# Transformer layer: gated linear attention, pooling branch, routed mixture of experts

A Trainium2 kernel in Tile, and a series of changes to it. Each change is traced through the code, then its result is given.

The kernel takes 1,024 tokens of width 1,024 in eight tiles of 128, normalises and modulates them, and projects them with weights split into a high and a low float32r part. Gated linear attention and a pooling branch both write the tile `mix`, from which the output projection makes `x2_d`, while a router builds the token tables `idx` and `wtab`. The experts then run as units of one or more `Block`s: a gather by index fills one of the buffers `xbufs`, `rows()` transposes it, and `w1` and `w2`, with `gate` between them, multiply it by weights that `wslab` streams through the list `slabs` in ring order. A final loop handles blocks beyond the fixed capacities, and a tail normalises `x2_d` into `out`. Tile derives the waits between conflicting accesses from the order in which the code accesses each tile, and inside `tc.manual_schedule` the TensorE instructions keep code order.

## The inputs

The reference program's inputs, by name, type and shape:

~~~text
x: float32 [1, 1024, 1024]
c: float32 [1, 1024]
ctx: float32 [1, 256, 1024]
c_ctx: float32 [1024]
w_ada: float32 [1, 1024, 6144]
b_ada: float32 [1, 6144]
norm1_g: float32 [1, 1024]
w_in: float32 [1, 1024, 2080]
w_decay: float32 [1, 2, 16, 256]
b_decay: float32 [1, 2, 256]
gla_norm_g: float32 [1, 128]
w_pool: float32 [1, 4, 128, 128]
pool_scale: float32 [1, 512]
w_out: float32 [1, 1024, 1024]
norm2_g: float32 [1, 1024]
w_router_group: float32 [1, 1024, 4]
w_router_expert: float32 [1, 1024, 32]
w_expert_in: float32 [1, 32, 1024, 512]
w_expert_out: float32 [1, 32, 256, 1024]
final_norm_g: float32 [1024]
~~~

## The kernel

This version passes the check below. Parts that the changes do not touch are left out, as marked.

~~~python
import itertools
from contextlib import ExitStack
import concourse.bass as bass
import concourse.tile as tile
from concourse import mybir
from concourse.bass import ds
from concourse._compat import with_exitstack
F32 = mybir.dt.float32
F32R = mybir.dt.float32r
BF = mybir.dt.bfloat16
I32 = mybir.dt.int32
U32 = mybir.dt.uint32
AF = mybir.ActivationFunctionType
OP = mybir.AluOpType
AX = mybir.AxisListType
PSUM = bass.MemoryType.PSUM
DRAM = bass.MemoryType.DRAM
P = 128
D = 1024
NT = 8
NCT = 2
H = 4
E = 32
EPS = 1e-6
NX = 28
NS = 6
ND = E - NS
NP = NS // 2
N3 = 2
NQ = N3 + 4
NU = NP + NQ + ND - 2 * NQ - N3
CAPS = [64] * NS + [32] * 5 + [48] * 3 + [64] * 6 + [80] * 2 + [96] * 3 + [128] * 5 + [256] * 2
NDB = 2
C_B, C_A, C_1 = NS + N3, NS + N3 + NQ, NS + N3 + 2 * NQ
PLACES = [*range(NS), *range(NS + 1, NS + 2 * N3, 2), *range(NS, NS + 2 * N3, 2), *range(NS + 2 * N3, C_A),
          *range(C_1 - 1, C_A - 1, -1), *range(C_1, E)]
ORDER = [*range(NP), 9, 10, 11, 12, 5, 13, 6, 19, 14, 7, 15, 20, 16, 17, 8, 3, 18, 4]
N_W1 = 7
N_W2 = 2
NXB = 3
BIG = 1.0e6
O_ID, O_MF, O_MB, O_CF, O_CB, O_DM, O_LE = (128 * j for j in range(7))
O_IND = 896
O_S2 = 898
O_TRI = 900
O_IO = 1028
O_I8 = 1156
O_TOK = 1164
O_RK = 1165
O_CP = O_RK + E
O_X = O_CP + E
N_CST = O_X + NX
def constants():
# ... lines 54 to 56 left out
    c = np.zeros((P, N_CST), np.float32)
    half = P // 2
    c[:, O_ID:O_ID + P] = s == t
    c[:, O_MF:O_MF + P] = ((s <= t).astype(np.float32) - (s < half)) / 16.0
    c[:, O_MB:O_MB + P] = ((s >= t).astype(np.float32) - (s >= half)) / 16.0
    c[:, O_CF:O_CF + P] = (s > t) / 16.0
    c[:, O_CB:O_CB + P] = (s < t) / 16.0
# ... lines 64 to 66 left out
    c[:, O_TRI:O_TRI + P] = s < t
    c[:half, O_IND] = 1.0 / 16.0
    c[half:, O_IND + 1] = 1.0 / 16.0
    for j in range(4):
        c[32 * j, O_S2] = 1.0
# ... lines 72 to 78 left out
    for g, w in enumerate((2, 4, 8, 16)):
# ... lines 80 to 85 left out
        inv[g] = 1.0 / (cnt[0][:, None] * cnt[1][None, :]).astype(np.float32)
    return c, inv.reshape(4, 1024)
def row_bcast(ap_row, n, parts=P):
    return bass.AP(tensor=ap_row.tensor, offset=ap_row.offset, ap=[[0, parts], [1, n]])
@with_exitstack
def hybrid_layer(ctx, tc, x, c, ctx_in, c_ctx, w_ada, b_ada, norm1_g, w_in, w_decay, b_decay, gla_norm_g,
                 w_pool, pool_scale, w_out, norm2_g, w_rg, w_re, w_e_in, w_e_out, final_g, cst_d, inv_d, out):
    nc = tc.nc
    ve, sc, gp, te, sy = nc.vector, nc.scalar, nc.gpsimd, nc.tensor, nc.sync
    x = x[0]
    ctx_in = ctx_in[0]
    w_ada = w_ada[0]
    b_ada = b_ada[0]
    w_in = w_in[0]
    w_out = w_out[0]
    w_e_in = w_e_in[0]
    w_e_out = w_e_out[0]
    out = out[0]
    const = ctx.enter_context(tc.tile_pool(name="const", bufs=1))
    dram = ctx.enter_context(tc.tile_pool(name="scratch", bufs=1, space=DRAM))
    kvb_d = [dram.tile([P, 1280], F32, name=f"kvb_d{i}") for i in range(NT)]
    g_d = [dram.tile([P, 512], F32, name=f"g_d{i}") for i in range(NT)]
    mod_d = dram.tile([4096], F32, name="mod_d")
    h2_d = dram.tile([D, D], F32, name="h2_d")
    x2_d = dram.tile([D, D], F32, name="x2_d")
    tab_d = dram.tile([P, NX, 4], I32, name="tab_d")
    ident = const.tile([P, P], F32, name="ident")
    mhalf = const.tile([P, 8], F32, name="mhalf")
    phe = ExitStack()
    early = phe.enter_context(tc.tile_pool(name="early", bufs=1, side="right"))
    cse = early.tile([P, O_TRI - O_MF], F32, name="cse")
# ... lines 117 to 122 left out
    rowp = phr.enter_context(tc.tile_pool(name="rowp", bufs=1, side="right"))
    xp = phx.enter_context(tc.tile_pool(name="xp", bufs=4, side="right"))
    cc = xp.tile([16, P], F32, name="cc", bufs=1)
    vec = xp.tile([28, P], F32, name="vec", bufs=1)
    cT = early.tile([P, 8, 32], F32, name="cT")
    Acol = early.tile([P, 2, 8], F32, name="Acol")
    Scol = early.tile([P, 2, 8], F32, name="Scol")
    vcol = early.tile([P, 28], F32, name="vcol")
    n1col, pscol, shcol, sccol = vcol[:, 0:8], vcol[:, 8:12], vcol[:, 12:20], vcol[:, 20:28]
    sel2 = early.tile([P, 2], F32, name="sel2")
    gnb = early.tile([P, P], F32, name="gnb")
    sc.dma_start(cc[0:8], c.rearrange("b (k p) -> (b k) p", p=P))
    sc.dma_start(cc[8:16], c_ctx.rearrange("(k p) -> k p", p=P))
    gp.dma_start(vec[0:8], norm1_g.rearrange("b (k p) -> (b k) p", p=P))
    gp.dma_start(vec[8:12], pool_scale.rearrange("b (k p) -> (b k) p", p=P))
    gp.dma_start(vec[12:28], b_ada[0:2048].rearrange("(k p) -> k p", p=P))
    gp.memset(mhalf, -0.5)
    gp.memset(cT, 0.0)
    def rms_rstd(dst, ss, n, width):
        ve.tensor_scalar(dst, ss, 1.0 / width, EPS, op0=OP.mult, op1=OP.add)
        gp.tensor_tensor(dst, dst, mhalf[:, :n], OP.pow)
    def split(hi, lo, src, en=ve):
        sc.activation(hi, src, AF.Copy)
        en.tensor_tensor(lo, src, hi.bitcast(F32), OP.subtract)
    ps = ctx.enter_context(tc.tile_pool(name="ps", bufs=1, space=PSUM))
    turn = {}
    def bank(*banks):
        turn[banks] = (turn.get(banks, -1) + 1) % len(banks)
        b = banks[turn[banks]]
        return ps.tile([P, 512], F32, name=f"bank{b}", tag=f"bank{b}")
    def row_vec(pool, name, src):
        t = pool.tile([8, P], F32, name=name)
        sy.dma_start(t, src.rearrange("(k n) -> k n", n=P))
        return t
    def spread(dst, vec, k0):
        for j in range(4):
            te.matmul(dst[:, j * P:(j + 1) * P], lhsT=ident[0:8, k0 + j:k0 + j + 1].to_broadcast([8, P]), rhs=vec,
                      start=True, stop=True)
    mixp = ExitStack()
    mp = mixp.enter_context(tc.tile_pool(name="mixp", bufs=1))
    mix = mp.tile([P, NT, 8, P], F32, name="mix")
    flat = mix.rearrange("p i k n -> p (i k n)")
    pcol = [flat[:, (4 + g) * D:(5 + g) * D] for g in range(4)]
    ph1 = ExitStack()
    main = ph1.enter_context(tc.tile_pool(name="main", bufs=1))
    wst = main
    hall = main.tile([P, 8, 1280], F32, name="hall")
    def load_split(pool, cols, tag, kper=2, w=w_in, bufs=4):
        n = sum(b - a for a, b in cols)
        his, los = [], []
        def step(kk):
            raw = wst.tile([P, 1024], F32, name="wraw", tag="wraw", bufs=2)[:, 0:kper * n]
# ... lines 175 to 180 left out
            hi = pool.tile([P, kper, n], F32R, name=tag + "h", tag=tag + "h", bufs=bufs)
            lo = pool.tile([P, kper, n], F32R, name=tag + "l", tag=tag + "l", bufs=bufs)
            split(hi, lo, raw)
            for j in range(kper):
                his.append(hi[:, j])
                los.append(lo[:, j])
        return (his, los), [(lambda kk=kk: step(kk)) for kk in range(8 // kper)]
    def tile_split(i, en=ve):
        hh = wst.tile([P, 8, P], F32R, name="hh", bufs=2)
        hl = wst.tile([P, 8, P], F32R, name="hl", bufs=2)
        split(hh, hl, hall[:, :, i * P:(i + 1) * P], en)
        return hh, hl
    def tokproj(dst, hs, w, ks=range(8)):
        (ah, al), (bh, bl) = hs, w
        for k in ks:
            te.matmul(dst, lhsT=ah[:, k], rhs=bh[k], start=(k == 0), stop=False)
            te.matmul(dst, lhsT=ah[:, k], rhs=bl[k], start=False, stop=False)
            te.matmul(dst, lhsT=al[:, k], rhs=bh[k], start=False, stop=(k == 7))
    arow = [None]
    def ada_row(b, g, k):
        if k == 0:
            bg = rowp.tile([P, 256], F32, name="bg", bufs=1)
# ... lines 203 to 206 left out
        wt = rowp.tile([P, D], F32, name="wat", bufs=3)
# ... lines 208 to 214 left out
    with tc.tile_pool(name="pp", bufs=2) as pp, \
# ... lines 216 to 218 left out
        def x_load(i):
            xs = xts[i] = xp.tile([P, D], F32, name="xs")
            sy.dma_start(xs, x[i * P:(i + 1) * P] if i < NT else ctx_in[(i - NT) * P:(i - NT + 1) * P])
        rs = {}
        def x_sq(i):
            junk = xp.tile([P, D], BF, name="junk", bufs=1)
            ss = xp.tile([P, 1], F32, name="ss")
            sc.activation(junk, xts[i], AF.Square, accum_out=ss)
            rs[i] = xp.tile([P, 1], F32, name="rstd")
            rms_rstd(rs[i], ss, 1, float(D))
        def x_scale(i):
            ve.tensor_scalar(xts[i], xts[i], rs[i], None, op0=OP.mult)
# ... lines 231 to 243 left out
        def ada_load(kp):
            raw = wraw[kp] = wst.tile([P, 2, 512], F32, name="wraw", tag="wraw", bufs=2)
            sy.dma_start(raw, w_in[kp * 256:(kp + 1) * 256, 1568:2080].rearrange("(k p) n -> p k n", p=P))
            wa[kp] = []
            for kk in range(2):
                for s in range(2):
                    n = 4 * kp + 2 * kk + s
                    t = (rowp.tile([P, D], F32, name="wat", bufs=3) if n % 7 < 3 else
                         xp.tile([P, D], F32, name="wa", bufs=4)).rearrange("p (k n) -> p k n", n=256)
# ... lines 253 to 256 left out
        def ada_cols(kp):
            acc = bank(6)
            for kk in range(2):
                for s in range(2):
                    for j in range(4):
                        te.matmul(acc[32 * j:32 * j + 32, 256 * s:256 * s + 256], lhsT=cT[:, 4 * kk + j, :],
                                  rhs=wa[kp][2 * kk + s][:, j], start=(kk + s == 0), stop=(kk + s == 2))
            r = ada[kp] = xp.tile([P, 512], F32, name="adar", bufs=2)
            ve.tensor_copy(r, acc)
# ... lines 266 to 275 left out
        def wp_split(kp):
            hi = pp.tile([P, 2, 512], F32R, name="wph", bufs=4)
            lo = pp.tile([P, 2, 512], F32R, name="wpl", bufs=4)
            split(hi, lo, wraw[kp])
            for j in range(2):
                wph[2 * kp + j] = hi[:, j]
                wpl[2 * kp + j] = lo[:, j]
        def affine(en, k, lo, hi, t):
            en.tensor_scalar(hall[:, k, lo:hi], hall[:, k, lo:hi], Acol[:, t, k:k + 1], Scol[:, t, k:k + 1],
                             op0=OP.mult, op1=OP.add)
        ph_ = {}
        def prep(half, k, first=True):
            if first:
                affine(ve, k, half * 512, half * 512 + 512, 0)
            hh = pp.tile([P, 512], F32R, name="phh", bufs=3)
            hl = pp.tile([P, 512], F32R, name="phl", bufs=3)
            split(hh, hl, hall[:, k, half * 512:(half + 1) * 512])
            ph_[half, k] = hh, hl
        def pool_mm(acc, half, k, gs):
            hh, hl = ph_[half, k]
            for g in gs:
                cs = slice(g * P, (g + 1) * P)
                te.matmul(acc[g], lhsT=wph[k][:, cs], rhs=hh, start=(k == 0), stop=False)
                te.matmul(acc[g], lhsT=wpl[k][:, cs], rhs=hh, start=False, stop=False)
            for g in gs:
                cs = slice(g * P, (g + 1) * P)
                te.matmul(acc[g], lhsT=wph[k][:, cs], rhs=hl, start=False, stop=(k == 7))
        def pool_out(acc, half, gs):
            for g in gs:
                dst = pcol[g][:, half * 512:(half + 1) * 512]
                if g % 2:
                    ve.tensor_copy(dst, acc[g])
                else:
                    sc.activation(dst, acc[g], AF.Copy)
# ... lines 310 to 365 left out
        def row_step():
            n = next(rows_)
            ada_row(6 + n // 8, 2 + n // 8, n % 8)
# ... lines 369 to 413 left out
        gpool = phg.enter_context(tc.tile_pool(name="gp", bufs=2, side="right"))
# ... lines 415 to 427 left out
    def pool_group(g):
# ... lines 429 to 432 left out
        inv = kvw.tile([P, D], F32, name="inv")
# ... lines 434 to 469 left out
    kvw = phw.enter_context(tc.tile_pool(name="kvw", bufs=1))
    for g in range(4):
        pool_group(g)
    wdec = kvw.tile([33, H, 2, 64], F32, name="wdec")
# ... lines 474 to 477 left out
    aexts = [kvw.tile([P, 33], F32, name=f"aext{j}") for j in range(2)]
# ... lines 479 to 482 left out
    for i in range(NT):
# ... lines 484 to 486 left out
        gs = gpool.tile([P, 512], F32, name="gs")
# ... lines 488 to 497 left out
    smain = phs.enter_context(tc.tile_pool(name="smain", bufs=1, side="right"))
    St = smain.tile([P, 2, H, P], F32, name="St")
    wpg = smain.tile([P, 4, P], F32, name="wpg")
    rows = smain.tile([24, P], F32, name="rows")
# ... lines 502 to 505 left out
    X = smain.tile([P, NT + NCT, 3, H], F32, name="X")
    dS = smain.tile([P, NT + NCT, H, P], F32, name="dS")
    def hview(ap):
        return ap.rearrange("p (h r d) -> p h r d", h=H, r=2)
    def dir_bcast(ap):
        return ap.rearrange("p (h d) -> p h d", h=H)[:, :, None, :].to_broadcast([P, H, 2, 64])
    def state_step(lo, n, i, prev, last):
        q = slice(lo, lo + 64)
        nxt = St[q, n % 2]
        if not last:
            for h in range(H):
                ve.scalar_tensor_tensor(nxt[:, h], prev[:, h], X[q, i, 2, h:h + 1], dS[q, i, h],
                                        op0=OP.mult, op1=OP.add)
        if i < NT:
            ve.tensor_tensor(dS[q, i], prev, X[q, i, 0, :][:, :, None].to_broadcast([64, H, P]), OP.mult)
        return nxt
    with tc.tile_pool(name="kv", bufs=2) as kv:
# ... lines 523 to 525 left out
        def k_proj(n, ks):
            if ks[0] == 0:
                st[n] = dict(hs=tile_split(order[n]), pk=bank(2, 3))
            tokproj(st[n]["pk"][:, 0:288], st[n]["hs"], wka, ks)
        def v_proj(n, ks):
            if ks[0] == 0:
                st[n]["pv"] = bank(6, 4)
            tokproj(st[n]["pv"], st[n]["hs"], wv, ks)
        def decay_in(n):
            s = st[n]
            kvb = s["kvb"] = kv.tile([P, 1280], F32, name="kvb")
# ... lines 537 to 541 left out
            aT = s["aT"] = kv.tile([33, P], F32, name="aT")
            ve.tensor_copy(aT, pa[0:33, 0:P])
        def decay(n):
# ... lines 545 to 547 left out
            t1 = s["t1"] = kv.tile([P, 512], F32, name="t1")
            la = s["la"] = kv.tile([P, 512], F32, name="la")
# ... lines 550 to 589 left out
        def q_proj(i):
            hs = tile_split(i)
            pq = bank(2, 3)
            tokproj(pq[:, 0:256], hs, wq)
            sc.activation(hall[:, i, D:], pq[:, 0:256], AF.Copy, scale=0.125)
        def v_out(n):
            s = st[n]
            sc.activation(s["kvb"][:, 768:1280], s["pv"], AF.Copy)
            if order[n] < NT:
                sy.dma_start(kvb_d[order[n]], s["kvb"])
# ... lines 600 to 632 left out
    wop = ph1.enter_context(tc.tile_pool(name="wop", bufs=1))
# ... lines 634 to 638 left out
    rc = rp.enter_context(tc.tile_pool(name="rc", bufs=1))
    wr = rc.tile([P, 8, 36], F32, name="wr")
    sy.dma_start(wr[:, :, 0:4], w_rg[0].rearrange("(k p) n -> p k n", p=P))
    sy.dma_start(wr[:, :, 4:36], w_re[0].rearrange("(k p) n -> p k n", p=P))
    tri = rc.tile([P, P], BF, name="tri")
    ones = rc.tile([P, P], BF, name="ones")
    gp.dma_start(tri, cst_d[:, O_TRI:O_TRI + P])
    gp.memset(ones, 1.0)
    csl = rc.tile([P, N_CST - O_IO], F32, name="csl")
    sy.dma_start(csl, cst_d[:, O_IO:])
    iota, i8, tok0, places, caps, xnum = (csl[:, o - O_IO:o - O_IO + n] for o, n in
                                          ((O_IO, P), (O_I8, 8), (O_TOK, 1), (O_RK, E), (O_CP, E), (O_X, NX)))
    bias = rc.tile([P, 36], F32, name="bias")
    lga = rc.tile([P, NT, 36], F32, name="lga")
    ss0 = rc.tile([P, NT], F32, name="ss0")
    def logit_part(src):
        pt = bank(6, 4, 5)
        for j in range(4):
            te.transpose(pt[:, j * P:(j + 1) * P], src[:, j * P:(j + 1) * P], ident)
        return pt
    def logit_mm(b, xT):
        pl = bank(3)[:, 0:36]
        for j in range(4):
            te.matmul(pl, lhsT=xT[:, j], rhs=wr[:, 4 * b + j], start=(j == 0), stop=(j == 3))
        return pl
    def out_proj(i, w):
        hh = wst.tile([P, 8, P], F32R, name="hh", bufs=2)
        hl = wst.tile([P, 8, P], F32R, name="hl", bufs=2)
        src = mix[:, i]
        sc.activation(hh, src, AF.Copy)
        (gp if i and w is not wo else ve).tensor_tensor(hl, src, hh.bitcast(F32), OP.subtract)
        return bank(2) if w is wo else bank(0, 2), (hh, hl)
    with tc.tile_pool(name="qp", bufs=2) as qp:
        wbs = qp.tile([P, 36], F32, name="wbs", bufs=1)
        onef = qp.tile([P, P], F32, name="onef", bufs=1)
        gp.memset(onef, 1.0)
        def pool_mix(half):
            po = [bank(0, 1, 7, 6) for g in range(4)]
            for g in range(4):
                te.matmul(po[g], lhsT=wpg[:, g], rhs=pcol[g][:, half * 512:(half + 1) * 512], start=True, stop=True)
            for g in range(4):
                sc.activation(mix[:, 4 * half:4 * half + 4, 4 + g], po[g].rearrange("p (i n) -> p i n", i=4), AF.Copy,
                              scale=pscol[:, g:g + 1])
        def router_cols():
            pt = bank(6, 4, 5)
            te.transpose(pt[:, 0:24], rows, ident[:24, :24])
            col = qp.tile([P, 24], F32, name="col", bufs=1)
            ve.tensor_copy(col, pt[:, 0:24])
            ve.scalar_tensor_tensor(col[:, 8:16], col[:, 8:16], 1.0, col[:, 16:24], op0=OP.add, op1=OP.mult)
            wb = qp.tile([P, 8, 36], F32, name="wb", bufs=1)
            ve.tensor_tensor(wb, wr, col[:, 0:8][:, :, None].to_broadcast([P, 8, 36]), OP.mult)
            ve.tensor_tensor(wr, wr, col[:, 8:16][:, :, None].to_broadcast([P, 8, 36]), OP.mult)
            ve.tensor_reduce(wbs, wb.rearrange("p k n -> p n k"), AX.X, OP.add)
        def router_bias():
            pb = bank(6, 4, 5)
            te.matmul(pb[:, 0:36], lhsT=onef, rhs=wbs, start=True, stop=True)
            ve.tensor_copy(bias, pb[:, 0:36])
        at = {}
        def qk_rows(i):
            s = at[i] = {}
            kvb = hall[:, i, 0:D]
            sy.dma_start(kvb, kvb_d[i][:, 0:D])
            vb = qp.tile([P, 256], F32, name="vb", bufs=3)
            sy.dma_start(vb, kvb_d[i][:, D:])
            s["v"] = [kvb[:, 768:896], kvb[:, 896:1024], vb[:, 0:P], vb[:, P:]]
            s["g"] = qp.tile([P, 512], F32, name="gs2")
            sy.dma_start(s["g"], g_d[i])
            kb = s["kb"] = qp.tile([P, 512], F32, name="kb")
            qb = s["qb"] = kvb[:, 0:512]
            sc.activation(kb, qb, AF.Exp, scale=-1.0)
            sc.activation(qb, qb, AF.Exp)
            (ve if i < 2 else gp).tensor_tensor(hview(kb), hview(kb), dir_bcast(kvb[:, 512:768]), OP.mult)
            ve.tensor_tensor(hview(qb), hview(qb), dir_bcast(hall[:, i, D:]), OP.mult)
        def qk_T(i):
            s = at[i]
            s["q"] = qp.tile([P, 512], F32, name="qbT", bufs=3)
            s["k"] = qp.tile([P, 512], F32, name="kbT")
# ... lines 716 to 723 left out
        def scores(i):
# ... lines 725 to 730 left out
            am = s["a"] = qp.tile([P, H, P], F32, name="am", bufs=1)
# ... lines 732 to 734 left out
        def mix_heads(i):
# ... lines 736 to 741 left out
            og = s["o"] = qp.tile([P, H, P], F32, name="og", bufs=1)
            sc.activation(og.rearrange("p h t -> p (h t)"), po, AF.Square)
            ss = qp.tile([P, H], F32, name="oss")
# ... lines 745 to 748 left out
        def mix_out(i):
            pt = bank(6, 4, 5)
            for h in range(H):
                te.transpose(pt[:, h * P:(h + 1) * P], at[i]["o"][:, h], ident)
            sc.activation(mix[:, i, 0:4], pt.rearrange("p (h t) -> p h t", h=H), AF.Copy)
        def out0(i):
            ts_ = slice(i * P, (i + 1) * P)
            xr = qp.tile([P, 512], F32, name="xr")
            sy.dma_start(xr, x[ts_, 0:512])
            po, hs = out_proj(i, wo)
            tokproj(po, hs, wo)
            x2 = at[i]["x2"] = qp.tile([P, 512], F32, name="x2h")
            ve.tensor_tensor(x2, po, gta[:, 0:512], OP.mult)
            ve.tensor_tensor(x2, x2, xr, OP.add)
            sy.dma_start(x2_d[ts_, 0:512], x2)
            sc.activation(xr, x2, AF.Square, accum_out=ss0[:, i:i + 1])
        def logit0(i):
            pt = logit_part(at[i]["x2"])
            xT = qp.tile([P, 4, P], F32, name="xT")
            sc.activation(xT, pt.rearrange("p (j t) -> p j t", j=4), AF.Copy)
            at[i]["xT"] = xT
        def logit0_mm(i):
            sc.activation(lga[:, i], logit_mm(0, at[i]["xT"]), AF.Copy)
        with tc.manual_schedule(engines={mybir.EngineType.PE}):
            qk_rows(0)
            router_cols()
            for half in range(2):
                pool_mix(half)
            router_bias()
            stages = ((mix_out, 3), (mix_heads, 2), (scores, 1), (qk_T, 0), (logit0_mm, 6), (logit0, 5), (out0, 4))
            for n in range(NT + 6):
# ... lines 780 to 783 left out
                if n == 3:
                    sc.dma_start(gta, row_bcast(mod_d[0:D], D))
                if n == 6:
                    sc.dma_start(shm, row_bcast(mod_d[D:2 * D], D))
                    sc.dma_start(scm, row_bcast(mod_d[2 * D:3 * D], D))
                    for b in range(2):
                        ns = slice(b * 512, (b + 1) * 512)
                        n2b = qp.tile([P, 512], F32, name="xr")
                        sc.dma_start(n2b, row_bcast(norm2_g[0, ns], 512))
                        ve.scalar_tensor_tensor(scm[:, ns], scm[:, ns], 1.0, n2b, op0=OP.add, op1=OP.mult)
                for stage, lag in stages:
                    if 0 <= n - lag < NT:
                        stage(n - lag)
    phs.close()
    phe.close()
    late = ctx.enter_context(tc.tile_pool(name="late", bufs=1, side="right"))
    idx = late.tile([P, E], I32, name="idx")
    wtab = late.tile([P, NU], F32, name="wtab")
    idx_x = late.tile([P, NX], I32, name="idx_x")
    wtab_x = late.tile([P, NX], F32, name="wtab_x")
    eid_x = late.tile([P, NX], I32, name="eid_x")
    nxm = late.tile([P, 1], I32, name="nxm")
    one = late
    w1p = ctx.enter_context(tc.tile_pool(name="w1p", bufs=1, side="right"))
    rt = ctx.enter_context(tc.tile_pool(name="rt", bufs=1, side="right"))
    ohall = one.tile([P, NT, 2, E], F32, name="ohall")
    ohb = one.tile([P, NT, E], BF, name="ohb")
    wgt = one.tile([P, NT, 2], F32, name="wgt")
    posall = one.tile([P, NT, 2], F32, name="posall")
    tok = one.tile([P, NT], F32, name="tok")
    rst = one.tile([P, NT], F32, name="rst")
# ... lines 815 to 817 left out
    op = ph2.enter_context(tc.tile_pool(name="op", bufs=2))
    x2b = [op.tile([P, D], F32, name=f"x2b{j}", bufs=1) for j in range(3)]
    h2b = [op.tile([P, D], F32, name=f"h2b{j}", bufs=1) for j in range(2)]
    xTb = [op.tile([P, 4, P], F32, name=f"xTb{j}", bufs=1) for j in range(2)]
    tsum = bank(7)
    def onehot(dst, val, top, m, n):
        t = rt.tile([P, m, 8], F32, name="oh_t", tag="oh_t")[:, :, 0:n]
        for i in range(m):
            ve.scalar_tensor_tensor(t[:, i], val[:, i], top[:, i], i8[:, 0:n], op0=OP.is_ge, op1=OP.mult)
        mn = rt.tile([P, m, 1], F32, name="oh_m", tag="oh_m")
        ve.tensor_reduce(mn[:, :, 0], t, AX.X, OP.min)
        ve.tensor_tensor(dst, i8[:, None, 0:n].to_broadcast([P, m, n]), mn.to_broadcast([P, m, n]), OP.is_equal)
    def route(a, b):
        m = b - a
        rs = slice(a, b)
        def tl(name, *shape):
            return rt.tile([P, m, *shape], F32, name=name, tag=name)
# ... lines 835 to 837 left out
        eg = tl("eg", 4)
        ve.tensor_tensor(eg, lg[:, :, 0:4], gm.to_broadcast([P, m, 4]), OP.subtract)
        sc.activation(eg, eg, AF.Exp)
        G = tl("G", 4)
        onehot(G, lg[:, :, 0:4], gm, m, 4)
        gsel = tl("gsel", 4, 8)
        ve.tensor_tensor(gsel, lg[:, :, 4:36].rearrange("p i (g e) -> p i g e", g=4),
                         G[:, :, :, None].to_broadcast([P, m, 4, 8]), OP.mult)
        s8 = tl("s8", 8)
        ve.tensor_reduce(s8, gsel.rearrange("p i g e -> p i e g"), AX.X, OP.add)
# ... lines 848 to 851 left out
        O = tl("O", 2, 8)
# ... lines 853 to 869 left out
    def counts(a, b):
        pcum = bank(1)[:, 0:(b - a) * E].rearrange("p (i e) -> p i e", e=E)
        for i in range(a, b):
            for j in range(i):
                te.matmul(pcum[:, i - a], lhsT=ones, rhs=ohb[:, j], start=(j == 0), stop=False)
            te.matmul(pcum[:, i - a], lhsT=tri, rhs=ohb[:, i], start=(i == 0), stop=True)
        return pcum
    def place(a, b, pcum):
# ... lines 878 to 880 left out
        jk = rt.tile([P, m, 2, E], F32, name="jk", tag="jk")
        V = rt.tile([P, m, 2, 2, E], F32, name="V", tag="V")
        en.tensor_tensor(V[:, :, :, 0], ohall[:, rs],
                         tok[:, rs, None, None].to_broadcast([P, m, 2, E]), OP.mult)
        en.tensor_tensor(V[:, :, :, 1], ohall[:, rs], wgt[:, rs, :, None].to_broadcast([P, m, 2, E]), OP.mult)
        ve.tensor_tensor(jk, ohall[:, rs], pcum[:, :, None, :].to_broadcast([P, m, 2, E]), OP.mult)
        ve.tensor_reduce(posall[:, rs], jk, AX.X, OP.add)
        S = rt.tile([P, m, 2, P], F32, name="S", tag="S")
        for i in range(a, b):
            for ch in range(2):
                ve.tensor_scalar(S[:, i - a, ch], iota, posall[:, i, ch:ch + 1], None, op0=OP.is_equal)
        return V, S
    def tables(a, b, V, S):
        for i in range(a, b):
            for ch in range(2):
                te.matmul(tsum[:, 0:2 * E], lhsT=S[:, i - a, ch], rhs=V[:, i - a, ch].rearrange("p a e -> p (a e)"),
                          start=(i == 0 and ch == 0), stop=(i == NT - 1 and ch == 1))
    def finish_idx(ix, tokens):
        ve.tensor_scalar(ix, tokens, BIG, None, op0=OP.add)
    wo2, wo2_steps = load_split(wop, [(512, 1024)], "wo", w=w_out)
    def slab(pool, tag, bufs=1):
        return pool.tile([P, D], F32, name=tag, tag=tag, bufs=bufs)
    slabs = hslab[3:10] + [slab(w1p, f"wx{j}") for j in range(N_W1)] + [slab(wst, "wraw", 2) for j in range(2)]
    slabs += [mix[:, j].rearrange("p k n -> p (k n)") for j in range(NT)]
    slabs += [slab(wst, "hl", 2) for j in range(2)]
    ring = [0]
    def wslab(src):
        t = slabs[ring[0] % len(slabs)]
        ring[0] += 1
        for h in range(2):
            half = src[h * P:(h + 1) * P] if src.shape[0] > P else src[:, h * 512:(h + 1) * 512]
            sy.dma_start(t[:, h * 512:(h + 1) * 512], half)
        return t
    def expert_slab(e, j):
        src = w_e_in if j < 4 else w_e_out
        src = src[e] if isinstance(e, int) else src[ds(e, 1), :, :].rearrange("a k n -> (a k) n")
        n = 256 if j < 4 else P
        return wslab(src[(j % 4) * n:(j % 4 + 1) * n])
    po1, x1, h1 = {}, {}, {}
    def out1_in(i):
        ts_ = slice(i * P, (i + 1) * P)
        xr = x1[i] = op.tile([P, 512], F32, name="xr")
        sy.dma_start(xr, x[ts_, 512:1024])
        sy.dma_start(x2b[i % 3][:, 0:512], x2_d[ts_, 0:512])
        po1[i], h1[i] = out_proj(i, wo2)
    def out1_x2(i):
        x2 = x2b[i % 3]
        ve.tensor_tensor(x2[:, 512:], po1[i], gta[:, 512:], OP.mult)
        ve.tensor_tensor(x2[:, 512:], x2[:, 512:], x1[i], OP.add)
        sy.dma_start(x2_d[i * P:(i + 1) * P, 512:], x2[:, 512:])
        sc.activation(h2b[i % 2][:, 512:], x2[:, 512:], AF.Square, accum_out=rst[:, i:i + 1])
    def out1_rstd(i):
        ss = rst[:, i:i + 1]
        ve.tensor_tensor(ss, ss, ss0[:, i:i + 1], OP.add)
        rms_rstd(ss, ss, 1, float(D))
# ... lines 936 to 945 left out
    def logit1(i):
        pt = logit_part(x2b[i % 3][:, 512:])
        sc.activation(xTb[i % 2], pt.rearrange("p (j t) -> p j t", j=4), AF.Copy)
    def logit1_mm(i):
        pl = logit_mm(1, xTb[i % 2])
        ve.scalar_tensor_tensor(lga[:, i], pl, rst[:, i:i + 1], lga[:, i], op0=OP.mult, op1=OP.add)
    with tc.manual_schedule(engines={mybir.EngineType.PE, mybir.EngineType.DVE}):
# ... lines 953 to 979 left out
        i = NT - 1
        next(rB, None)
        logit1(i)
        pcum = counts(3, 5)
        out1_h2(i)
        logit1_mm(i)
        group = (3, 5) + place(3, 5, pcum)
        next(rC)
        next(rC, None)
        tables(*group)
        tables(5, 8, *place(5, 8, counts(5, 8)))
        tfin = rt.tile([P, 2 * E], F32, name="tfin")
        ve.tensor_copy(tfin, tsum[:, 0:2 * E])
        finish_idx(idx[:, 0:NS], tsum[:, ND:E])
        tfin = rt.tile([P, 2 * E], F32, name="tfin")
        ve.tensor_copy(tfin, tsum[:, 0:2 * E])
    ph2.close()
    ph3 = ExitStack()
    mo = ph3.enter_context(tc.tile_pool(name="mo", bufs=2))
    slabs += [slab(wop, tag, 4) for tag in ("woh", "wol") for j in range(4)]
    gtm = mo.tile([P, D], F32, name="gtm", bufs=1)
    gm8 = row_vec(late, "gm8", mod_d[3 * D:4 * D])
    fg8 = row_vec(late, "fg8", final_g)
    xbufs = hslab[0:NXB]
    slabs += [slab(mo, f"wz{j}") for j in range(N_W2)]
    ecol = iota[:, 0:E]
    cnt = one.tile([P, E], F32, name="cnt")
    rank = one.tile([E, 1], F32, name="rank")
    M = one.tile([E, E], F32, name="M")
    eid = one.tile([1, E], I32, name="eid")
    def expert_order():
        pt = bank(0, 2, 1)
        for j in range(NT):
            te.matmul(pt[:, 0:E], lhsT=ones, rhs=ohb[:, j], start=(j == 0), stop=(j == NT - 1))
        ve.tensor_copy(cnt, pt[:, 0:E])
        key = one.tile([E, E], F32, name="key")
        t = one.tile([E, E], F32, name="key_t")
        col = one.tile([E, 1], F32, name="key_c")
        ve.scalar_tensor_tensor(key, cnt[0:E], float(E), ecol[0:E], op0=OP.mult, op1=OP.add)
        ve.tensor_scalar(key[:, ND:], ecol[0:E, ND:], -float(E), None, op0=OP.add)
        ve.tensor_tensor(t, key, ident[0:E, 0:E], OP.mult)
        ve.tensor_reduce(col, t, AX.X, OP.add)
        ve.tensor_scalar(t, key, col, None, op0=OP.is_lt)
        ve.tensor_reduce(rank, t, AX.X, OP.add)
        ve.tensor_scalar(M, places[0:E], rank, None, op0=OP.is_equal)
    def order_tables():
        pe = bank(0, 2, 1)
        te.matmul(pe[0:1, 0:E], lhsT=tok0[0:E], rhs=M, start=True, stop=True)
        ve.tensor_scalar(eid, pe[0:1, 0:E], -1.0, None, op0=OP.add)
        pt = bank(7)
        for a in range(2):
            te.transpose(pt[0:E, a * P:(a + 1) * P], tfin[:, a * E:(a + 1) * E], ident)
        tT = rt.tile([E, 2, P], F32, name="tT")
        ve.tensor_copy(tT, pt[0:E, 0:2 * P].rearrange("p (a n) -> p a n", a=2))
        pt = bank(0, 2, 1)
        te.matmul(pt[:, 0:ND], lhsT=tT[:, 0], rhs=M[:, NS:], start=True, stop=True)
        w = pt[:, ND:ND + NU]
        te.matmul(w[0:64, 0:NP], lhsT=tT[:, 1, 0:64], rhs=M[:, 0:NP], start=True, stop=True)
        te.matmul(w[64:P, 0:NP], lhsT=tT[:, 1, 0:64], rhs=M[:, NP:NS], start=True, stop=True)
        te.matmul(w[0:64, NP:], lhsT=tT[:, 1, 0:64], rhs=M[:, C_A:], start=True, stop=True)
        te.matmul(w[64:P, NP:NP + NQ], lhsT=tT[:, 1, 0:64], rhs=M[:, C_B:C_A], start=True, stop=True)
        te.matmul(w[96:P, NP:NP + N3], lhsT=tT[:, 1, 0:32], rhs=M[:, NS:C_B], start=True, stop=True)
        te.matmul(w[64:P, NP + NQ:], lhsT=tT[:, 1, 64:P], rhs=M[:, C_1:], start=True, stop=True)
        finish_idx(idx[:, NS:], pt[:, 0:ND])
        ve.tensor_copy(wtab, w)
    def excess(dst, src):
        ve.tensor_scalar(dst, src, 0.0, None, op0=OP.is_gt)
        for j in range(1, 8):
            if j % 4 == 0:
                yield
            ve.scalar_tensor_tensor(dst, src, float(P * j), dst, op0=OP.is_gt, op1=OP.add)
    def extra_blocks():
        ones_e = one.tile([E, P], F32, name="ones_e")
        gp.memset(ones_e, 1.0)
        zer = one.tile([P, E], F32, name="zer")
        gp.memset(zer, 0.0)
        dg = one.tile([E, 3, E], F32, name="dg")
        cap = one.tile([E, 1], F32, name="cap")
# ... lines 1058 to 1065 left out
        er = one.tile([P, 3, E], F32, name="er")
        ve.tensor_copy(er[:, 0:2], pt[:, 0:2 * E].rearrange("p (a e) -> p a e", a=2))
        over = one.tile([P, E], F32, name="over")
        nx = one.tile([P, E], F32, name="nx")
# ... lines 1070 to 1084 left out
        obt = rt.tile([P, 3, 2, P], F32, name="S", tag="S").rearrange("p a b n -> p (a b n)")
        obt = obt[:, 0:NT * 2 * E].rearrange("p (n e) -> p n e", e=E)
        oh = ohall.rearrange("p i c e -> p (i c) e")
        pr = one.tile([P, 3, NT * 2], F32, name="pr")
# ... lines 1089 to 1096 left out
        q, tm, fl, slot, sec = (one.tile([P, NT * 2], F32, name=f"xq{j}") for j in range(5))
# ... lines 1098 to 1118 left out
        for i in range(0, NT, 2):
            ox = rt.tile([P, 4, NX], F32, name="ox")
            ve.tensor_tensor(ox, xnum[:, None, :].to_broadcast([P, 4, NX]),
                             xb[:, 2 * i:2 * i + 4, None].to_broadcast([P, 4, NX]), OP.is_equal)
            V = rt.tile([P, 4, 2, NX], F32, name="Vx")
# ... lines 1124 to 1129 left out
            for j in range(4):
                n = 2 * i + j
                S = rt.tile([P, P], F32, name="Sx", bufs=2)
# ... lines 1133 to 1137 left out
        tfx = rt.tile([P, 2 * NX], F32, name="tfx")
# ... lines 1139 to 1141 left out
        tab = one.tile([P, NX, 4], I32, name="tab")
# ... lines 1143 to 1148 left out
    class Block:
        def __init__(self, parts, wt):
            self.parts = [(ev, pre, bass.IndirectOffsetOnAxis(ap=ix[0:hi - lo].bitcast(U32), axis=0), slice(lo, hi))
                          for ev, pre, ix, lo, hi in parts]
            self.m = m = parts[-1][4]
            self.wt = wt[0:m]
        def gather(self):
            self.xg = xbufs[nblk[0] % NXB][0:self.m]
            nblk[0] += 1
            for ev, pre, ix, q in self.parts:
                gp.indirect_dma_start(out=self.xg[q], out_offset=None, in_=h2_d, in_offset=ix, bounds_check=D - 1,
                                      oob_is_err=False)
        def weights(self, j):
            for ev, pre, ix, q in self.parts:
                if j not in pre:
                    if callable(ev):
                        if "e" not in pre:
                            pre["e"] = ev()
                        ev = pre["e"]
                    pre[j] = expert_slab(ev, j)
                yield pre[j], q
        def rows(self):
            m = self.m
            self.xT = wst.tile([P, 8, P], F32, name="hh", bufs=2)[:, :, 0:m]
            for b in range(2):
                pt = bank(6, 4)[:, 0:4 * m]
                for j in range(4):
                    k = 4 * b + j
                    te.transpose(pt[:, j * m:(j + 1) * m], self.xg[:, k * P:(k + 1) * P], ident[0:m, 0:m])
                pt = pt.rearrange("p (j t) -> p j t", j=4)
                if b:
                    ve.tensor_copy(self.xT[:, 4:8], pt)
                else:
                    sc.activation(self.xT[:, 0:4], pt, AF.Copy)
        def w1(self, kk):
            if kk == 0:
                self.ph = bank(5, 3)
            ws = list(self.weights(kk))
            for j in range(2):
                k = 2 * kk + j
                for w, q in ws:
                    te.matmul(self.ph[q], lhsT=self.xT[:, k, q], rhs=w[:, j * 512:(j + 1) * 512], start=(k == 0),
                              stop=(k == 7))
        def gate(self):
            m = self.m
            ga = self.ga = mo.tile([P, 256], F32, name="ga")[0:m]
            sc.activation(ga, self.ph[0:m, 0:256], AF.Silu)
            ve.tensor_tensor(ga, ga, self.ph[0:m, 256:512], OP.mult)
        def gate_T(self):
            m = self.m
            pt = bank(6, 4)[:, 0:2 * m]
            for j in range(2):
                te.transpose(pt[:, j * m:(j + 1) * m], self.ga[:, j * P:(j + 1) * P], ident[0:m, 0:m])
            self.gT = mo.tile([P, 2, P], F32, name="gT")[:, :, 0:m]
            sc.activation(self.gT, pt.rearrange("p (j t) -> p j t", j=2), AF.Copy)
        def w2(self):
# ... lines 1205 to 1212 left out
            y = mo.tile([P, D], F32, name="y")[0:m]
# ... lines 1214 to 1219 left out
    def part(c, lo):
        ev = ND + c if c < NS else lambda: sy.value_load(eid[0:1, c:c + 1], min_val=0, max_val=E - 1)
        return ev, {}, idx[:, c:c + 1], lo, lo + min(CAPS[PLACES[c]], P)
    extra = extra_blocks()
    units = []
    second = set()
    for u in ORDER:
        wt = wtab[:, u:u + 1]
        if u < NP + NQ:
            k = u - NP
            parts = [part(u, 0), part(u + NP, 64)] if k < 0 else [part(C_A + k, 0), part(C_B + k, 64)]
            if 0 <= k < N3:
                parts.append(part(NS + k, 96))
            units.append([Block(parts, wt)])
            continue
        c = C_1 + u - NP - NQ
        p = part(c, 0)
        units.append([Block([p], wt)])
# ... lines 1238 to 1241 left out
            second.add(b)
    blocks = [b for u in units for b in u]
    row_order, gather_order = iter(blocks), iter(blocks)
    def gather():
        b = next(gather_order, None)
        if b:
            if b in second:
                for _ in extra:
                    pass
            b.gather()
    def rows():
        next(row_order).rows()
        gather()
    with tc.manual_schedule(engines={mybir.EngineType.PE}):
        for _ in range(NXB):
            gather()
        expert_order()
        next(row_order).rows()
        for n in range(-1, len(units)):
            u, v, w = (units[n + k] if 0 <= n + k < len(units) else [] for k in range(3))
            for kk in range(2):
# ... lines 1263 to 1265 left out
                b.gate_T()
            if n < 0:
                order_tables()
                gather()
                for h in range(2):
                    pt = bank(0, 2, 1)
                    spread(pt, gm8, 4 * h)
                    sc.activation(gtm[:, h * 512:(h + 1) * 512], pt, AF.Copy)
            for b in v:
                b.w1(2)
            if n >= 1:
                next(extra, None)
            todo = len(w)
            if todo and len(v) == 1:
                rows()
                todo -= 1
            for b in v:
                b.w1(3)
                if todo:
                    rows()
                    todo -= 1
            for b in v:
                b.gate()
            if n >= 1:
                next(extra, None)
            for b in u:
                b.w2()
            if n >= 1:
                next(extra, None)
    nxv = nc.values_load(nxm[0:1, 0:1], min_val=NDB, max_val=NX)
    with tc.For_i(NDB, nxv) as n:
        row = mo.tile([P, 4], I32, name="row")
        sy.dma_start(row, tab_d[:, ds(n, 1), :].rearrange("p a f -> p (a f)"))
        ev = sy.value_load(row[0:1, 1:2], min_val=0, max_val=E - 1)
        b = Block([(ev, {}, row[:, 0:1], 0, P)], row[:, 2:3].bitcast(F32))
        b.gather()
        b.rows()
        for kk in range(4):
            b.w1(kk)
# ... lines 1305 to 1310 left out
    mixp.close()
    with tc.tile_pool(name="tail", bufs=2) as tl:
        fgb = tl.tile([P, D], F32, name="fgb", bufs=1)
        for h in range(2):
            pt = bank(0, 2, 1)
            spread(pt, fg8, 4 * h)
            sc.activation(fgb[:, h * 512:(h + 1) * 512], pt, AF.Copy)
        y1 = [tl.tile([P, D], F32, name="y1", bufs=NT) for i in range(NT)]
        for i in range(NT):
            (sy if i % 2 else sc).dma_start(y1[i], x2_d[i * P:(i + 1) * P])
        for i in range(NT):
            jk = tl.tile([P, D], BF, name="jk3")
            ss = tl.tile([P, 1], F32, name="ss3")
            sc.activation(jk, y1[i], AF.Square, accum_out=ss)
            rms_rstd(ss, ss, 1, float(D))
            ve.scalar_tensor_tensor(y1[i], y1[i], ss, fgb, op0=OP.mult, op1=OP.mult)
            sy.dma_start(out[i * P:(i + 1) * P], y1[i])
_INS = ["x", "c", "ctx", "c_ctx", "w_ada", "b_ada", "norm1_g", "w_in", "w_decay", "b_decay", "gla_norm_g", "w_pool",
        "pool_scale", "w_out", "norm2_g", "w_router_group", "w_router_expert", "w_expert_in", "w_expert_out",
        "final_norm_g"]
_OUTS = [((1, 1024, 1024), "float32")]
def kernel(**inputs):
# ... lines 1333 to 1341 left out
    for name, a in named:
        arrays[f"in_{name}_dram"] = a
        args.append(nc.dram_tensor(f"in_{name}_dram", a.shape, _mybir.dt.from_np(a.dtype), kind="ExternalInput").ap())
    for i, (shape, dtype) in enumerate(_OUTS):
        dt = _mybir.dt.from_np(_np.dtype(dtype))
        args.append(nc.dram_tensor(f"out_{i}_dram", shape, dt, kind="ExternalOutput").ap())
# ... lines 1348 to 1352 left out
~~~

## The check

Each version is built for the chip and then run in the instruction-level simulator with its race detector on. The run must end, and the outputs must be finite and agree with the reference within bounds. A version can fail by a data race (a PSUM bank conflict among them), a semaphore race, a deadlock, NaN or inf, wrong values, a read of memory that it has not written, or a refusal by the build. The simulator fills memory that was never written with NaN and refuses most reads of bytes that still belong to an earlier tile. Tile gives a tile its slot at its first write; tiles of one tag take their slots in the order in which the code first writes them, while other ready work may be reordered; a deadlock over slots is found when the kernel is built.

## Change 1, to the kernel above

~~~diff
--- before.py
+++ after.py
@@ -34,7 +34,7 @@
 C_B, C_A, C_1 = NS + N3, NS + N3 + NQ, NS + N3 + 2 * NQ
 PLACES = [*range(NS), *range(NS + 1, NS + 2 * N3, 2), *range(NS, NS + 2 * N3, 2), *range(NS + 2 * N3, C_A),
           *range(C_1 - 1, C_A - 1, -1), *range(C_1, E)]
-ORDER = [*range(NP), 9, 10, 11, 12, 5, 13, 6, 19, 14, 7, 15, 20, 16, 17, 8, 3, 18, 4]
+ORDER = [*range(NP), 9, 3, 10, 11, 5, 12, 6, 13, 14, 4, 15, 16, 7, 19, 17, 20, 18, 8]
 N_W1 = 7
 N_W2 = 2
 NXB = 3
@@ -998,10 +998,9 @@
     mo = ph3.enter_context(tc.tile_pool(name="mo", bufs=2))
     slabs += [slab(wop, tag, 4) for tag in ("woh", "wol") for j in range(4)]
     gtm = mo.tile([P, D], F32, name="gtm", bufs=1)
-    gm8 = row_vec(late, "gm8", mod_d[3 * D:4 * D])
-    fg8 = row_vec(late, "fg8", final_g)
     xbufs = hslab[0:NXB]
     slabs += [slab(mo, f"wz{j}") for j in range(N_W2)]
+    sc.dma_start(gtm, row_bcast(mod_d[3 * D:4 * D], D))
     ecol = iota[:, 0:E]
     cnt = one.tile([P, E], F32, name="cnt")
     rank = one.tile([E, 1], F32, name="rank")
@@ -1267,10 +1266,6 @@
             if n < 0:
                 order_tables()
                 gather()
-                for h in range(2):
-                    pt = bank(0, 2, 1)
-                    spread(pt, gm8, 4 * h)
-                    sc.activation(gtm[:, h * 512:(h + 1) * 512], pt, AF.Copy)
             for b in v:
                 b.w1(2)
             if n >= 1:
@@ -1311,13 +1306,11 @@
     mixp.close()
     with tc.tile_pool(name="tail", bufs=2) as tl:
         fgb = tl.tile([P, D], F32, name="fgb", bufs=1)
-        for h in range(2):
-            pt = bank(0, 2, 1)
-            spread(pt, fg8, 4 * h)
-            sc.activation(fgb[:, h * 512:(h + 1) * 512], pt, AF.Copy)
         y1 = [tl.tile([P, D], F32, name="y1", bufs=NT) for i in range(NT)]
         for i in range(NT):
             (sy if i % 2 else sc).dma_start(y1[i], x2_d[i * P:(i + 1) * P])
+            if i == 1:
+                sc.dma_start(fgb, row_bcast(final_g, D))
         for i in range(NT):
             jk = tl.tile([P, D], BF, name="jk3")
             ss = tl.tile([P, 1], F32, name="ss3")
~~~

The change reorders the expert units in `ORDER` and fills `gtm` and `fgb` by broadcast DMAs from `mod_d` and `final_g` instead of `spread` matmuls and copies. Two things are to be checked: whether the new `ORDER` names every unit once and `extra` is finished before any block in `second` is gathered, and whether both DMAs are ordered against the writes of `mod_d` and earlier users of those bytes.

`ORDER` still begins with 0, 1, 2, and its other eighteen entries are 3 to 20, each once, so all `NU` = 3 + 6 + 26 - 12 - 2 = 21 units are built. Units 0 to 2 use `idx` columns 0 to 5. The fourth, unit 9, uses column 20, and the `gather()` behind `order_tables()` fetches it. Units 19 and 20 (c = 30 and 31, `CAPS` 256) now stand at places 16 and 18. In `gather()`, `for _ in extra:` runs the generator dry directly before `b.gather()` of a block in `second`, whatever its place.

`mod_d` is a Tile tile in DRAM. `row_vec` read `mod_d[3 * D:4 * D]` at this point of the code; the new DMA reads the same 1,024 floats there, so every write coded earlier becomes a wait. `final_g` is an input.

`gtm` and `fgb` get their slots at these DMAs, which wait for the release of tiles that held the bytes. The `ve.scalar_tensor_tensor` reading `fgb` is coded after its DMA and waits for completion.

Verdict: it passes the check.

Result: the version passed the check.

## Change 2, on top of change 1

This one passes the check and is taken as given; later changes start from it.

~~~diff
--- before.py
+++ after.py
@@ -150,14 +150,6 @@
         turn[banks] = (turn.get(banks, -1) + 1) % len(banks)
         b = banks[turn[banks]]
         return ps.tile([P, 512], F32, name=f"bank{b}", tag=f"bank{b}")
-    def row_vec(pool, name, src):
-        t = pool.tile([8, P], F32, name=name)
-        sy.dma_start(t, src.rearrange("(k n) -> k n", n=P))
-        return t
-    def spread(dst, vec, k0):
-        for j in range(4):
-            te.matmul(dst[:, j * P:(j + 1) * P], lhsT=ident[0:8, k0 + j:k0 + j + 1].to_broadcast([8, P]), rhs=vec,
-                      start=True, stop=True)
     mixp = ExitStack()
     mp = mixp.enter_context(tc.tile_pool(name="mixp", bufs=1))
     mix = mp.tile([P, NT, 8, P], F32, name="mix")
@@ -997,9 +989,11 @@
     ph3 = ExitStack()
     mo = ph3.enter_context(tc.tile_pool(name="mo", bufs=2))
     slabs += [slab(wop, tag, 4) for tag in ("woh", "wol") for j in range(4)]
+    xbufs = [mo.tile([P, D], F32, name="xg0", bufs=1)]
     gtm = mo.tile([P, D], F32, name="gtm", bufs=1)
-    xbufs = hslab[0:NXB]
-    slabs += [slab(mo, f"wz{j}") for j in range(N_W2)]
+    xbufs += [mo.tile([P, D], F32, name=f"xg{j}", bufs=1) for j in range(1, NXB)]
+    for t in xbufs:
+        ve.memset(t, 0.0)
     sc.dma_start(gtm, row_bcast(mod_d[3 * D:4 * D], D))
     ecol = iota[:, 0:E]
     cnt = one.tile([P, E], F32, name="cnt")
~~~

## Change 3, on top of change 2

~~~diff
--- before.py
+++ after.py
@@ -989,11 +989,9 @@
     ph3 = ExitStack()
     mo = ph3.enter_context(tc.tile_pool(name="mo", bufs=2))
     slabs += [slab(wop, tag, 4) for tag in ("woh", "wol") for j in range(4)]
-    xbufs = [mo.tile([P, D], F32, name="xg0", bufs=1)]
     gtm = mo.tile([P, D], F32, name="gtm", bufs=1)
-    xbufs += [mo.tile([P, D], F32, name=f"xg{j}", bufs=1) for j in range(1, NXB)]
-    for t in xbufs:
-        ve.memset(t, 0.0)
+    xbufs = hslab[0:NXB]
+    slabs += [slab(mo, f"wz{j}") for j in range(N_W2)]
     sc.dma_start(gtm, row_bcast(mod_d[3 * D:4 * D], D))
     ecol = iota[:, 0:E]
     cnt = one.tile([P, E], F32, name="cnt")
@@ -1235,21 +1233,19 @@
             second.add(b)
     blocks = [b for u in units for b in u]
     row_order, gather_order = iter(blocks), iter(blocks)
-    def gather():
+    def rows():
+        next(row_order).rows()
         b = next(gather_order, None)
         if b:
             if b in second:
                 for _ in extra:
                     pass
             b.gather()
-    def rows():
-        next(row_order).rows()
-        gather()
     with tc.manual_schedule(engines={mybir.EngineType.PE}):
         for _ in range(NXB):
-            gather()
+            next(gather_order).gather()
         expert_order()
-        next(row_order).rows()
+        rows()
         for n in range(-1, len(units)):
             u, v, w = (units[n + k] if 0 <= n + k < len(units) else [] for k in range(3))
             for kk in range(2):
@@ -1259,7 +1255,6 @@
                 b.gate_T()
             if n < 0:
                 order_tables()
-                gather()
             for b in v:
                 b.w1(2)
             if n >= 1:
~~~

The change returns `xbufs` to `hslab[0:NXB]`, restores the `wz` slabs, and moves the gather that followed `order_tables` into the `rows()` call after `expert_order`, with `NXB` still 3. Two things are to be checked: whether the buffers in `hslab[0:3]` are disjoint from every slab in the ring, and whether each gather comes after the write of the `idx` columns it reads.

The ring takes `hslab[3:10]`, tiles of `w1p`, `wst`, `wop` and `mo`, and the eight slices of `mix`. `xbufs` is `hslab[0:3]`, so no weight lands in a gather buffer, and buffer k % 3 is refilled only after the transposes of block k.

`NXB` is 3, so the opening loop gathers units 0, 1 and 2, which use `idx` columns 0 to 5, written by `finish_idx(idx[:, 0:NS], tsum[:, ND:E])`. After `expert_order()`, `rows()` transposes block 0 and at once gathers block 3. `ORDER[3]` is 9, so c = 20 + 9 - 3 - 6 = 20, and with `CAPS` 80 the gather reads `idx[0:80, 20:21]`.

Column 20 is written only by `finish_idx(idx[:, NS:], pt[:, 0:ND])` in `order_tables()`, called later, at n = -1. Tile follows code order: the gather gets no wait on that write, and the write is held behind the gather. `idx` took its slot at the write of columns 0 to 5, in `late` on the right side, where pools such as `smain` with `dS` had just closed. The gather reads an earlier tile's bytes as token numbers.

Verdict: it reads memory that it has not written, or goes out of bounds.

Result: the version read memory that it had not written, or went out of bounds.

~~~text
RuntimeError: Attempt to read data for sbuf tensor idx_3735 (id: 464) accessed memory that's potentially conflicting with
  - dS_1484 (line 499, id: 246)
~~~

## Change 4, on top of change 2

~~~diff
--- before.py
+++ after.py
@@ -989,11 +989,9 @@
     ph3 = ExitStack()
     mo = ph3.enter_context(tc.tile_pool(name="mo", bufs=2))
     slabs += [slab(wop, tag, 4) for tag in ("woh", "wol") for j in range(4)]
-    xbufs = [mo.tile([P, D], F32, name="xg0", bufs=1)]
     gtm = mo.tile([P, D], F32, name="gtm", bufs=1)
-    xbufs += [mo.tile([P, D], F32, name=f"xg{j}", bufs=1) for j in range(1, NXB)]
-    for t in xbufs:
-        ve.memset(t, 0.0)
+    xbufs = hslab[0:NXB]
+    slabs += [slab(mo, f"wz{j}") for j in range(N_W2)]
     sc.dma_start(gtm, row_bcast(mod_d[3 * D:4 * D], D))
     ecol = iota[:, 0:E]
     cnt = one.tile([P, E], F32, name="cnt")
@@ -1259,7 +1257,6 @@
                 b.gate_T()
             if n < 0:
                 order_tables()
-                gather()
             for b in v:
                 b.w1(2)
             if n >= 1:
~~~

The change returns `xbufs` to `hslab[0:NXB]` without memsets, restores the `wz` slabs, and removes the `gather()` call after `order_tables`. Two things are to be checked: whether every block is still gathered into its buffer before its `rows()` reads it, and whether rows that a gather skips hold written, finite data in `hslab[0:3]`.

The opening loop gathers blocks 0, 1 and 2, and `next(row_order).rows()` reads block 0. From k = 1 on, each `rows()` transposes block k and then gathers block k + 2, so block 3 is gathered behind block 1 and read two calls later. Its buffer, (k + 2) % 3 = (k - 1) % 3, held block k - 1, transposed one call before, and Tile holds the gather for those reads. Block 3 is unit 9, column 20; the `rows()` that gathers it comes behind `order_tables()` at n = -1, which wrote `idx[:, NS:]`.

The line that defines `hslab` is left out; its ten slabs, 10 x 1,024 floats, match the 8 x 1,280 of `hall`. `qk_rows` fills `hall[:, i, 0:D]` and `q_proj` fills `hall[:, i, D:]`, finite operands of the attention. An empty slot's index becomes `BIG`, beyond `bounds_check=D - 1`, so its row keeps the finite numbers written there last, the later writes into `gta`, `shm` and `scm`, which are `hslab[0:3]`, or an earlier gathered token. In `te.transpose` a finite stale row stays in its own column of `xT`, and `w1` turns that column into that slot's own row. The kernel at the top, which passes, fills the same buffers without memsets. The ring takes `hslab[3:10]` only, so weights never enter these buffers.

Verdict: it passes the check.

Result: the version passed the check.

## Change 5, on top of change 2

~~~diff
--- before.py
+++ after.py
@@ -35,9 +35,9 @@
 PLACES = [*range(NS), *range(NS + 1, NS + 2 * N3, 2), *range(NS, NS + 2 * N3, 2), *range(NS + 2 * N3, C_A),
           *range(C_1 - 1, C_A - 1, -1), *range(C_1, E)]
 ORDER = [*range(NP), 9, 3, 10, 11, 5, 12, 6, 13, 14, 4, 15, 16, 7, 19, 17, 20, 18, 8]
-N_W1 = 7
-N_W2 = 2
-NXB = 3
+N_W1 = 3
+N_W2 = 3
+NXB = 2
 BIG = 1.0e6
 O_ID, O_MF, O_MB, O_CF, O_CB, O_DM, O_LE = (128 * j for j in range(7))
 O_IND = 896
@@ -664,13 +664,11 @@
         wbs = qp.tile([P, 36], F32, name="wbs", bufs=1)
         onef = qp.tile([P, P], F32, name="onef", bufs=1)
         gp.memset(onef, 1.0)
-        def pool_mix(half):
-            po = [bank(0, 1, 7, 6) for g in range(4)]
-            for g in range(4):
-                te.matmul(po[g], lhsT=wpg[:, g], rhs=pcol[g][:, half * 512:(half + 1) * 512], start=True, stop=True)
-            for g in range(4):
-                sc.activation(mix[:, 4 * half:4 * half + 4, 4 + g], po[g].rearrange("p (i n) -> p i n", i=4), AF.Copy,
-                              scale=pscol[:, g:g + 1])
+        def pool_mix(half, g):
+            po = bank(0, 1, 7, 6)
+            te.matmul(po, lhsT=wpg[:, g], rhs=pcol[g][:, half * 512:(half + 1) * 512], start=True, stop=True)
+            sc.activation(mix[:, 4 * half:4 * half + 4, 4 + g], po.rearrange("p (i n) -> p i n", i=4), AF.Copy,
+                          scale=pscol[:, g:g + 1])
         def router_cols():
             pt = bank(6, 4, 5)
             te.transpose(pt[:, 0:24], rows, ident[:24, :24])
@@ -765,7 +763,8 @@
             qk_rows(0)
             router_cols()
             for half in range(2):
-                pool_mix(half)
+                for g in range(4):
+                    pool_mix(half, g)
             router_bias()
             stages = ((mix_out, 3), (mix_heads, 2), (scores, 1), (qk_T, 0), (logit0_mm, 6), (logit0, 5), (out0, 4))
             for n in range(NT + 6):
@@ -789,12 +788,16 @@
     phs.close()
     phe.close()
     late = ctx.enter_context(tc.tile_pool(name="late", bufs=1, side="right"))
+    gtm = late.tile([P, D], F32, name="gtm")
     idx = late.tile([P, E], I32, name="idx")
     wtab = late.tile([P, NU], F32, name="wtab")
     idx_x = late.tile([P, NX], I32, name="idx_x")
     wtab_x = late.tile([P, NX], F32, name="wtab_x")
     eid_x = late.tile([P, NX], I32, name="eid_x")
     nxm = late.tile([P, 1], I32, name="nxm")
+    xbufs = [late.tile([P, D], F32, name=f"xg{j}") for j in range(NXB)]
+    for t in xbufs:
+        gp.memset(t, 0.0)
     one = late
     w1p = ctx.enter_context(tc.tile_pool(name="w1p", bufs=1, side="right"))
     rt = ctx.enter_context(tc.tile_pool(name="rt", bufs=1, side="right"))
@@ -811,6 +814,7 @@
     x2b = [op.tile([P, D], F32, name=f"x2b{j}", bufs=1) for j in range(3)]
     h2b = [op.tile([P, D], F32, name=f"h2b{j}", bufs=1) for j in range(2)]
     xTb = [op.tile([P, 4, P], F32, name=f"xTb{j}", bufs=1) for j in range(2)]
+    sc.dma_start(gtm, row_bcast(mod_d[3 * D:4 * D], D))
     tsum = bank(7)
     def onehot(dst, val, top, m, n):
         t = rt.tile([P, m, 8], F32, name="oh_t", tag="oh_t")[:, :, 0:n]
@@ -893,7 +897,7 @@
     def slab(pool, tag, bufs=1):
         return pool.tile([P, D], F32, name=tag, tag=tag, bufs=bufs)
     slabs = hslab[3:10] + [slab(w1p, f"wx{j}") for j in range(N_W1)] + [slab(wst, "wraw", 2) for j in range(2)]
-    slabs += [mix[:, j].rearrange("p k n -> p (k n)") for j in range(NT)]
+    slabs += [mix[:, j].rearrange("p k n -> p (k n)") for j in range(NT)] + hslab[0:3]
     slabs += [slab(wst, "hl", 2) for j in range(2)]
     ring = [0]
     def wslab(src):
@@ -989,12 +993,7 @@
     ph3 = ExitStack()
     mo = ph3.enter_context(tc.tile_pool(name="mo", bufs=2))
     slabs += [slab(wop, tag, 4) for tag in ("woh", "wol") for j in range(4)]
-    xbufs = [mo.tile([P, D], F32, name="xg0", bufs=1)]
-    gtm = mo.tile([P, D], F32, name="gtm", bufs=1)
-    xbufs += [mo.tile([P, D], F32, name=f"xg{j}", bufs=1) for j in range(1, NXB)]
-    for t in xbufs:
-        ve.memset(t, 0.0)
-    sc.dma_start(gtm, row_bcast(mod_d[3 * D:4 * D], D))
+    slabs += [slab(mo, f"wz{j}") for j in range(N_W2)]
     ecol = iota[:, 0:E]
     cnt = one.tile([P, E], F32, name="cnt")
     rank = one.tile([E, 1], F32, name="rank")
@@ -1235,21 +1234,19 @@
             second.add(b)
     blocks = [b for u in units for b in u]
     row_order, gather_order = iter(blocks), iter(blocks)
-    def gather():
+    def rows():
+        next(row_order).rows()
         b = next(gather_order, None)
         if b:
             if b in second:
                 for _ in extra:
                     pass
             b.gather()
-    def rows():
-        next(row_order).rows()
-        gather()
     with tc.manual_schedule(engines={mybir.EngineType.PE}):
         for _ in range(NXB):
-            gather()
+            next(gather_order).gather()
         expert_order()
-        next(row_order).rows()
+        rows()
         for n in range(-1, len(units)):
             u, v, w = (units[n + k] if 0 <= n + k < len(units) else [] for k in range(3))
             for kk in range(2):
@@ -1259,7 +1256,6 @@
                 b.gate_T()
             if n < 0:
                 order_tables()
-                gather()
             for b in v:
                 b.w1(2)
             if n >= 1:
~~~

The change moves `gtm` and two zeroed `xbufs` to `late`, puts `hslab[0:3]` in the weight ring, gathers inside `rows()`, and makes `pool_mix` handle one `g` per call. Two things are to be checked: whether the gather before `order_tables` reads only written `idx` columns, and whether every `pool_mix` matmul reads `pcol` before a write to `mix` replaces those bytes.

With `NXB` 2 the opening gathers take units 0 and 1, and the `rows()` after `expert_order()` gathers unit 2. These use `idx` columns 0 to 5, all written by `finish_idx(idx[:, 0:NS], tsum[:, ND:E])`. Unit 9 with column 20 follows behind `order_tables()`.

`pcol[g]` is `flat[:, (4 + g) * D:(5 + g) * D]`, and one index i of `mix` spans 8 x 128 = 1,024 floats, so `pcol[g]` is the storage of `mix[:, 4 + g]`. For half 0 the outputs go to i = 0 to 3, clear of every `pcol`. For half 1, `pool_mix(1, 0)` writes `mix[:, 4:8, 4]`, which is columns 512 to 639 of all four `pcol`.

Next, `pool_mix(1, 1)` multiplies `pcol[1][:, 512:1024]`, whose first 128 columns are now outputs of g = 0. Its own result covers columns 640 to 767, so g = 2 reads 256 replaced columns, and g = 3 reads 384. The version it starts from issues all four matmuls of a half before the first activation. Tile orders the accesses as coded, so no race arises: the pooled features of tokens 512 to 895 are wrong.

Verdict: it gives wrong values.

Result: the version gave wrong values.

~~~text
output 0 (1, 1024, 1024): relative error 2.831e-01 (under 2e-2 is asked for); farthest at (0, 600, 412): 4.439744472503662 for -1.4159557819366455
~~~

## Change 6, on top of change 2

~~~diff
--- before.py
+++ after.py
@@ -893,7 +893,7 @@
     def slab(pool, tag, bufs=1):
         return pool.tile([P, D], F32, name=tag, tag=tag, bufs=bufs)
     slabs = hslab[3:10] + [slab(w1p, f"wx{j}") for j in range(N_W1)] + [slab(wst, "wraw", 2) for j in range(2)]
-    slabs += [mix[:, j].rearrange("p k n -> p (k n)") for j in range(NT)]
+    slabs += [mix[:, j].rearrange("p k n -> p (k n)") for j in range(NT)] + hslab[0:3]
     slabs += [slab(wst, "hl", 2) for j in range(2)]
     ring = [0]
     def wslab(src):
@@ -989,11 +989,9 @@
     ph3 = ExitStack()
     mo = ph3.enter_context(tc.tile_pool(name="mo", bufs=2))
     slabs += [slab(wop, tag, 4) for tag in ("woh", "wol") for j in range(4)]
-    xbufs = [mo.tile([P, D], F32, name="xg0", bufs=1)]
     gtm = mo.tile([P, D], F32, name="gtm", bufs=1)
-    xbufs += [mo.tile([P, D], F32, name=f"xg{j}", bufs=1) for j in range(1, NXB)]
-    for t in xbufs:
-        ve.memset(t, 0.0)
+    xbufs = hslab[0:NXB]
+    slabs += [slab(mo, f"wz{j}") for j in range(N_W2)]
     sc.dma_start(gtm, row_bcast(mod_d[3 * D:4 * D], D))
     ecol = iota[:, 0:E]
     cnt = one.tile([P, E], F32, name="cnt")
~~~

The change returns `xbufs` to `hslab[0:NXB]` without memsets, restores the `wz` slabs, and adds `hslab[0:3]` to the weight ring `slabs`. Two things are to be checked: whether rows that a gather skips hold written, finite data, and whether gathered rows and expert weights that share bytes of `hslab` are each consumed before the other is written.

The ten slabs of `hslab`, whose definition is left out, match the 8 x 1,280 floats of `hall`, which `qk_rows` and `q_proj` fill with the attention's finite operands. A row that a gather skips therefore holds written data.

In `slabs`, 7 + 7 + 2 + 8 = 24 entries stand before `hslab[0:3]`, giving them ring places 24 to 26, and the same three slabs are `xbufs`. After the `gather()` behind `order_tables()`, blocks 3, 1 and 2 wait in `hslab[0]`, `hslab[1]` and `hslab[2]`. Each later `rows()` transposes one block and at once gathers another into its buffer, so between these calls all three buffers hold unread rows until the gathers run out.

`w1` draws one slab per part for each of four `kk`, so two-part units 0 to 2 draw 24 slabs in `w1` alone, and the ring passes place 24 with most of the 21 units still to come. The weight DMA then overwrites a gathered block before its `rows()`. Tile orders gather, weight DMA and transposes as coded, without a race, so `rows()` transposes expert weights as tokens and the unit's outputs are wrong.

Verdict: it gives wrong values.

Result: the version gave wrong values.

~~~text
output 0 (1, 1024, 1024): relative error 1.908e-01 (under 2e-2 is asked for); farthest at (0, 691, 256): -1.332831859588623 for 2.6131784915924072
~~~
